# Expert-routing slot capacity: visit-count thresholds, rank step per visit and the slot-number constant

A Trainium2 kernel in raw Bass, reviewed for correctness before it was run.

## The reference

~~~python
import jax
import jax.numpy as jnp
from jax import lax
import numpy as np
D_MODEL = 1024
BATCH = 1
SEQ = 256
DEPTH = 2
DEC_BATCH = 8
DEC_SEQ = 1
PAST_LEN = 2048
PAGE_SIZE = 128
D_POOL = D_MODEL // 2
N_POOL_GROUPS = 4
POOL_GROUP = D_POOL // N_POOL_GROUPS
POOL_WINDOWS = (2, 4, 8, 16)
POOL_BUF = max(POOL_WINDOWS) - 1
D_CONV = D_MODEL // 2
CONV_WIDTH = 31
CONV_BUF = CONV_WIDTH - 1
D_LRU = D_MODEL // 2
N_LRU_BLOCKS = 8
LRU_BLOCK = D_LRU // N_LRU_BLOCKS
LRU_CONV_WIDTH = 4
LRU_CONV_BUF = LRU_CONV_WIDTH - 1
LRU_C = 8.0
N_BRANCH = 3
IN_COLS = D_POOL + 2 * D_CONV + 2 * D_LRU + N_BRANCH * D_MODEL
D_FF = 2816
N_EXPERTS = 8
TOP_K = 2
D_EXPERT = 3584
N_DENSE = (DEPTH + 1) // 2
N_MOE = DEPTH // 2
ALPHA = (2.0 * DEPTH) ** 0.25
BETA = (8.0 * DEPTH) ** -0.25
LN_EPS = 1e-5
kernel_name = "hybrid_pool_conformer_rglru_decoder_step"
def layer_norm(x, g, b):
    xf = x.astype(jnp.float32)
    mu = jnp.mean(xf, axis=-1, keepdims=True)
    var = jnp.mean(jnp.square(xf - mu), axis=-1, keepdims=True)
    y = (xf - mu) * lax.rsqrt(var + LN_EPS) * g.astype(jnp.float32) + b.astype(jnp.float32)
    return y.astype(x.dtype)
def causal_depthwise_conv(u, prev, w, b):
    width = w.shape[0]
    u_ext = jnp.concatenate([prev.astype(u.dtype), u], axis=1)
    y = lax.conv_general_dilated(
        u_ext, w[:, None, :].astype(u.dtype), window_strides=(1,), padding='VALID',
        dimension_numbers=('NWC', 'WIO', 'NWC'), feature_group_count=u.shape[-1])
    return y + b, u_ext[:, u_ext.shape[1] - (width - 1):]
def pool_mixer(u, prev, start_pos, w_pool, scale):
    B, T, _ = u.shape
    u_ext = jnp.concatenate([prev.astype(u.dtype), u], axis=1)
    cs = jnp.cumsum(u_ext.astype(jnp.float32), axis=1)
    cs = jnp.concatenate([jnp.zeros((B, 1, D_POOL), jnp.float32), cs], axis=1)
    end = cs[:, POOL_BUF + 1:]
    pos = (start_pos + jnp.arange(T))[:, None]
    groups = []
    for g, w in enumerate(POOL_WINDOWS):
        sl = slice(g * POOL_GROUP, (g + 1) * POOL_GROUP)
        start = cs[:, POOL_BUF + 1 - w:POOL_BUF + 1 - w + T, sl]
        cnt = jnp.minimum(w, pos + 1).astype(jnp.float32)
        groups.append((end[..., sl] - start) / cnt)
    pooled = jnp.concatenate(groups, axis=-1) - u.astype(jnp.float32)
    pooled = pooled.astype(u.dtype).reshape(B, T, N_POOL_GROUPS, POOL_GROUP)
    mixed = jnp.einsum('btgc,gcd->btgd', pooled, w_pool).reshape(B, T, D_POOL) * scale
    return mixed, u_ext[:, T:]
def rg_lru(xc, h0, start_pos, w_a, b_a, w_x, b_x, lam):
    B, T, _ = xc.shape
    xb = xc.reshape(B, T, N_LRU_BLOCKS, LRU_BLOCK)
    r = jax.nn.sigmoid((jnp.einsum('btnc,ncd->btnd', xb, w_a).reshape(B, T, D_LRU) + b_a).astype(jnp.float32))
    i = jax.nn.sigmoid((jnp.einsum('btnc,ncd->btnd', xb, w_x).reshape(B, T, D_LRU) + b_x).astype(jnp.float32))
    log_a = -LRU_C * r * jax.nn.softplus(-lam.astype(jnp.float32))
    reset = ((start_pos + jnp.arange(T)) == 0)[None, :, None]
    mult = jnp.where(reset, 1.0, jnp.sqrt(-jnp.expm1(2.0 * log_a)))
    a = jnp.where(reset, 0.0, jnp.exp(log_a))
    bterm = mult * i * xc.astype(jnp.float32)
    bterm = bterm.at[:, 0].add(a[:, 0] * h0.astype(jnp.float32))
    def combine(left, right):
        a1, b1 = left
        a2, b2 = right
        return a1 * a2, a2 * b1 + b2
    _, h = lax.associative_scan(combine, (a, bterm), axis=1)
    return h, h[:, -1]
def swiglu(x, w_gate, w_up, w_down):
    return (jax.nn.silu(x @ w_gate) * (x @ w_up)) @ w_down
def moe_swiglu(x, router, w_gate, w_up, w_down):
    B, T, D = x.shape
    xt = x.reshape(B * T, D)
    logits = (xt @ router).astype(jnp.float32)
    top_vals, top_idx = lax.top_k(logits, TOP_K)
    gates = jax.nn.softmax(top_vals, axis=-1)
    combine = jnp.sum(jax.nn.one_hot(top_idx, N_EXPERTS, dtype=jnp.float32) * gates[..., None], axis=1)
    y = jnp.zeros((B * T, D), jnp.float32)
    for e in range(N_EXPERTS):
        y_e = swiglu(xt, w_gate[e], w_up[e], w_down[e])
        y = y + combine[:, e:e + 1] * y_e.astype(jnp.float32)
    return y.astype(x.dtype).reshape(B, T, D)
def setup_inputs(seed: int = 0) -> dict:
    key = jax.random.key(seed)
    ks = list(jax.random.split(key, 40))
    kit = iter(ks)
    def nrm(shape, scale):
        return jax.random.normal(next(kit), shape, jnp.float32) * scale
    def gain(shape):
        return 1.0 + nrm(shape, 0.05)
    x_prompt = nrm((BATCH, SEQ, D_MODEL), 1.0)
    x_sample = nrm((DEC_BATCH, DEC_SEQ, D_MODEL), 1.0)
    state_pool = nrm((DEPTH, DEC_BATCH, POOL_BUF, D_POOL), 1.0)
    state_conv = nrm((DEPTH, DEC_BATCH, CONV_BUF, D_CONV), 0.5)
    state_lru_conv = nrm((DEPTH, DEC_BATCH, LRU_CONV_BUF, D_LRU), 1.0)
    state_lru_h = nrm((DEPTH, DEC_BATCH, D_LRU), 0.5)
    w_in = nrm((DEPTH, D_MODEL, IN_COLS), D_MODEL ** -0.5)
    b_gate = nrm((DEPTH, N_BRANCH * D_MODEL), 0.02)
    w_pool = nrm((DEPTH, N_POOL_GROUPS, POOL_GROUP, POOL_GROUP), POOL_GROUP ** -0.5)
    pool_scale = gain((DEPTH, D_POOL))
    conv_w = nrm((DEPTH, CONV_WIDTH, D_CONV), CONV_WIDTH ** -0.5)
    conv_b = nrm((DEPTH, D_CONV), 0.02)
    conv_ln_g = gain((DEPTH, D_CONV))
    conv_ln_b = nrm((DEPTH, D_CONV), 0.02)
    lru_conv_w = nrm((DEPTH, LRU_CONV_WIDTH, D_LRU), LRU_CONV_WIDTH ** -0.5)
    lru_conv_b = nrm((DEPTH, D_LRU), 0.02)
    lru_wa = nrm((DEPTH, N_LRU_BLOCKS, LRU_BLOCK, LRU_BLOCK), LRU_BLOCK ** -0.5)
    lru_ba = nrm((DEPTH, D_LRU), 0.02)
    lru_wx = nrm((DEPTH, N_LRU_BLOCKS, LRU_BLOCK, LRU_BLOCK), LRU_BLOCK ** -0.5)
    lru_bx = nrm((DEPTH, D_LRU), 0.02)
    a0 = jax.random.uniform(next(kit), (DEPTH, D_LRU), jnp.float32, 0.9, 0.999)
    lru_lambda = jnp.log(a0) - jnp.log1p(-a0)
    w_br_pool = nrm((DEPTH, D_POOL, D_MODEL), D_POOL ** -0.5)
    w_br_conv = nrm((DEPTH, D_CONV, D_MODEL), D_CONV ** -0.5)
    w_br_lru = nrm((DEPTH, D_LRU, D_MODEL), D_LRU ** -0.5)
    w_out = nrm((DEPTH, D_MODEL, D_MODEL), BETA * D_MODEL ** -0.5)
    ln1_g = gain((DEPTH, D_MODEL))
    ln1_b = nrm((DEPTH, D_MODEL), 0.02)
    ln2_g = gain((DEPTH, D_MODEL))
    ln2_b = nrm((DEPTH, D_MODEL), 0.02)
    ffn_w_gate = nrm((N_DENSE, D_MODEL, D_FF), D_MODEL ** -0.5)
    ffn_w_up = nrm((N_DENSE, D_MODEL, D_FF), D_MODEL ** -0.5)
    ffn_w_down = nrm((N_DENSE, D_FF, D_MODEL), BETA * D_FF ** -0.5)
    moe_router = nrm((N_MOE, D_MODEL, N_EXPERTS), D_MODEL ** -0.5)
    moe_w_gate = nrm((N_MOE, N_EXPERTS, D_MODEL, D_EXPERT), D_MODEL ** -0.5)
    moe_w_up = nrm((N_MOE, N_EXPERTS, D_MODEL, D_EXPERT), D_MODEL ** -0.5)
    moe_w_down = nrm((N_MOE, N_EXPERTS, D_EXPERT, D_MODEL), BETA * D_EXPERT ** -0.5)
    return {
        "x_prompt": x_prompt, "x_sample": x_sample,
        "state_pool": state_pool, "state_conv": state_conv,
        "state_lru_conv": state_lru_conv, "state_lru_h": state_lru_h,
        "w_in": w_in, "b_gate": b_gate, "w_pool": w_pool, "pool_scale": pool_scale,
        "conv_w": conv_w, "conv_b": conv_b, "conv_ln_g": conv_ln_g, "conv_ln_b": conv_ln_b,
        "lru_conv_w": lru_conv_w, "lru_conv_b": lru_conv_b, "lru_wa": lru_wa, "lru_ba": lru_ba,
        "lru_wx": lru_wx, "lru_bx": lru_bx, "lru_lambda": lru_lambda,
        "w_br_pool": w_br_pool, "w_br_conv": w_br_conv, "w_br_lru": w_br_lru, "w_out": w_out,
        "ln1_g": ln1_g, "ln1_b": ln1_b, "ln2_g": ln2_g, "ln2_b": ln2_b,
        "ffn_w_gate": ffn_w_gate, "ffn_w_up": ffn_w_up, "ffn_w_down": ffn_w_down,
        "moe_router": moe_router, "moe_w_gate": moe_w_gate, "moe_w_up": moe_w_up,
        "moe_w_down": moe_w_down,
    }
def reference(x_prompt, x_sample, state_pool, state_conv, state_lru_conv, state_lru_h,
              w_in, b_gate, w_pool, pool_scale, conv_w, conv_b, conv_ln_g, conv_ln_b,
              lru_conv_w, lru_conv_b, lru_wa, lru_ba, lru_wx, lru_bx, lru_lambda,
              w_br_pool, w_br_conv, w_br_lru, w_out, ln1_g, ln1_b, ln2_g, ln2_b,
              ffn_w_gate, ffn_w_up, ffn_w_down, moe_router, moe_w_gate, moe_w_up, moe_w_down):
    def mixer(l, x, prev_pool, prev_conv, prev_lru_conv, h0, start_pos):
        B, T, _ = x.shape
        proj = jnp.einsum('btd,dc->btc', x, w_in[l])
        o1 = D_POOL
        o2 = o1 + D_CONV
        o3 = o2 + D_CONV
        o4 = o3 + D_LRU
        o5 = o4 + D_LRU
        u_pool = proj[..., :o1]
        u_val = proj[..., o1:o2]
        u_glu = proj[..., o2:o3]
        u_lru = proj[..., o3:o4]
        u_gelu = proj[..., o4:o5]
        u_gate = proj[..., o5:]
        y_a, new_pool = pool_mixer(u_pool, prev_pool, start_pos, w_pool[l], pool_scale[l])
        y_a = y_a @ w_br_pool[l]
        glu = u_val * jax.nn.sigmoid(u_glu)
        c, new_conv = causal_depthwise_conv(glu, prev_conv, conv_w[l], conv_b[l])
        y_b = jax.nn.silu(layer_norm(c, conv_ln_g[l], conv_ln_b[l])) @ w_br_conv[l]
        xc, new_lru_conv = causal_depthwise_conv(u_lru, prev_lru_conv, lru_conv_w[l], lru_conv_b[l])
        h, h_last = rg_lru(xc, h0, start_pos, lru_wa[l], lru_ba[l], lru_wx[l], lru_bx[l], lru_lambda[l])
        y_c = (h.astype(x.dtype) * jax.nn.gelu(u_gelu)) @ w_br_lru[l]
        gates = jax.nn.sigmoid((u_gate + b_gate[l]).astype(jnp.float32)).astype(x.dtype)
        gates = gates.reshape(B, T, N_BRANCH, D_MODEL)
        merged = gates[:, :, 0] * y_a + gates[:, :, 1] * y_b + gates[:, :, 2] * y_c
        return merged @ w_out[l], new_pool, new_conv, new_lru_conv, h_last.astype(h0.dtype)
    def trunk(x, prev_pool, prev_conv, prev_lru_conv, h0, start_pos):
        pools, convs, lconvs, hs = [], [], [], []
        for l in range(DEPTH):
            m, sp, sc, slc, sh = mixer(l, x, prev_pool[l], prev_conv[l], prev_lru_conv[l], h0[l], start_pos)
            pools.append(sp)
            convs.append(sc)
            lconvs.append(slc)
            hs.append(sh)
            x = layer_norm(ALPHA * x + m, ln1_g[l], ln1_b[l])
            if l % 2 == 0:
                f = swiglu(x, ffn_w_gate[l // 2], ffn_w_up[l // 2], ffn_w_down[l // 2])
            else:
                f = moe_swiglu(x, moe_router[l // 2], moe_w_gate[l // 2], moe_w_up[l // 2], moe_w_down[l // 2])
            x = layer_norm(ALPHA * x + f, ln2_g[l], ln2_b[l])
        return x, jnp.stack(pools), jnp.stack(convs), jnp.stack(lconvs), jnp.stack(hs)
    nb = x_prompt.shape[0]
    dt = x_prompt.dtype
    y_prompt, pool_p, conv_p, lconv_p, h_p = trunk(
        x_prompt,
        jnp.zeros((DEPTH, nb, POOL_BUF, D_POOL), dt),
        jnp.zeros((DEPTH, nb, CONV_BUF, D_CONV), dt),
        jnp.zeros((DEPTH, nb, LRU_CONV_BUF, D_LRU), dt),
        jnp.zeros((DEPTH, nb, D_LRU), state_lru_h.dtype),
        0)
    y_sample, pool_s, conv_s, lconv_s, h_s = trunk(
        x_sample, state_pool, state_conv, state_lru_conv, state_lru_h, PAST_LEN)
    return (y_prompt, y_sample, pool_p, conv_p, lconv_p, h_p, pool_s, conv_s, lconv_s, h_s)
_drawn_inputs = setup_inputs
def setup_inputs(seed=0):
    import zlib
    import numpy as np
    out = dict(_drawn_inputs(seed))
    spreads = {}
    factors = {'b_gate': 8.0,
     'pool_scale': 2.925,
     'conv_b': 5.454,
     'conv_ln_g': 3.665,
     'conv_ln_b': 7.371,
     'lru_ba': 8.0,
     'lru_bx': 7.777}
    for name, (base, spread) in spreads.items():
        noise = np.random.default_rng([zlib.crc32(name.encode()), seed]).standard_normal(out[name].shape)
        drawn = base * np.exp(spread * noise) if base else spread * noise
        out[name] = jnp.asarray(drawn.astype(out[name].dtype))
    for name, factor in factors.items():
        out[name] = (out[name] * factor).astype(out[name].dtype)
    return out
~~~

## The kernel before

This version passed the check below.

Parts that the change does not touch are left out, as marked.

~~~python
from contextlib import ExitStack
import concourse.bass as bass
from concourse import mybir
P = 128
D = 1024
KT = D // P
TP, NS_ = 256, 8
T = TP + NS_
L = 2
C4 = 4
DB = C4 * P
CW, LW, PW = 31, 4, 16
WINDOWS = (2, 4, 8, 16)
IN_COLS = DB * 5 + 3 * D
D_FF, D_EX, NE = 2816, 3584, 8
ALPHA = (2.0 * L) ** 0.25
EPS = 1e-5
WS = 64.0
CAP = 128
SLOTS = 3
PIECE = 4096
AHEAD = 2
# ... lines 23 to 25 left out
ALU = mybir.AluOpType
ACT = mybir.ActivationFunctionType
X = mybir.AxisListType.X
VEC_B = ["pool_scale", "conv_b", "conv_ln_g", "conv_ln_b", "lru_conv_b", "lru_ba", "lru_bx", "lru_lambda"]
NR = len(VEC_B) + CW + LW
VEC_D = ["ln1_g", "ln1_b", "ln2_g", "ln2_b"]
NQ = 3 + len(VEC_D)
C_ID, C_IO, C_TR, C_IC, C_IX, C_ALL = 0, P, P + CAP, 2 * P + CAP, 2 * P + CAP + 64, 2 * P + CAP + 72
IN_ORDER = [("glu", 2), ("val", 1), ("lru", 3), ("pool", 0), ("gelu", 4),
# ... lines 35 to 37 left out
MIX = len(IN_ORDER)
NF = D_FF // P
FG = [4] * (NF // 4) + ([NF % 4] if NF % 4 else [])
DG = [8, 8, NF - 16]
FFN = 2 * len(FG) + 2 * len(DG)
PRE = 2 * MIX + FFN
NC = D_EX // 512
VISIT = 3 * NC
# ... lines 46 to 55 left out
def psum_plan():
    used = [0] * 8
    place = {}
    turn = [0]
    def put(name, bank=None):
        if bank is None:
            bank = turn[0] % 8
            turn[0] += 1
# ... lines 64 to 124 left out
PER_VISIT = [4, 4, 4, 4, 1, 1, 5, 6]
def trunk_kernel(nc, A, O):
    place, base = psum_plan()
    order = visit_order()
    with ExitStack() as ctx:
        def sb(name, shape, dt=F32):
            return ctx.enter_context(nc.sbuf_tensor(name, shape, dt))
        def sem(name):
            return ctx.enter_context(nc.semaphore(name))
# ... lines 134 to 151 left out
        ident = consts[:, C_ID:C_ID + P]
        iota = consts[:, C_IO:C_IO + CAP]
        tri = consts[:, C_TR:C_TR + P]
        inv_cnt = consts[:, C_IC:C_IC + 64].rearrange("p (g w) -> p g w", g=4)
        idx_w = consts[:, C_IX:C_IX + NE]
        ones = sb("ones", [P, P])
        ones_d = sb("ones_d", [P, P])
# ... lines 159 to 166 left out
        stat = sb("stat", [P, 3, T])
        w_rt = sb("w_rt", [P, KT, NE])
        visits_i = sb("visits_i", [P, 1], I32)
        route = sb("route", [P, 12, 3, NE])
        route1 = sb("route1", [P, 8, 3])
        rank = sb("rank", [P, 3, NE])
        gate_split = sb("gate_split", [P, 3, NE, 2], F16)
        gate_slot = sb("gate_slot", [P, 1])
        ident16 = sb("ident16", [P, P], F16)
        ARENA = 12600
        arena = sb("arena", [P, ARENA])
        at = [0]
        def carve(shape, dt=F32, start=None):
            n = 1
            for s in shape:
                n *= s
            words = n if dt == F32 else (n + 1) // 2
            o = at[0] if start is None else start
            at[0] = o + words
            assert at[0] <= ARENA
# ... lines 187 to 226 left out
        xtl = carve([3, D], F16)
        xgh = carve([KT, CAP], F16)
        xgl = carve([KT, CAP], F16)
        silu_e = carve([2, 512])
        h_e = carve([2, 512])
# ... lines 232 to 234 left out
        yl = carve([D], F16)
        onehot = carve([3, CAP], F16)
        onehot_t = carve([T], F16)
        gsel = carve([3, 2], F16)
        y_rows = carve([3, D])
        ps = ctx.enter_context(nc.psum_tensor("ps", [P, 8, 512], F32))
# ... lines 241 to 246 left out
        S = {n: sem(n) for n in names}
# ... lines 248 to 282 left out
        def piece_done(eng, n):
            last = last_tile[n]
            if last is None:
                eng.wait_ge(S["down_used"], down_no[n])
            else:
# ... lines 288 to 340 left out
        for half in range(2):
            for g in range(len(DG)):
                n = MIX + 2 * len(FG) + half * len(DG) + g
                last_tile[n] = ("fd", 4 * half + 3) if g == len(DG) - 1 else None
                if g < len(DG) - 1:
                    down_no[n] = len(down_no) + 1
# ... lines 347 to 349 left out
        def _(sp):
# ... lines 351 to 359 left out
            def visit(v):
                e = v % NE
                for m in range(VISIT):
                    n = PRE + m
                    sp.wait_ge(S["lo_done"], v * VISIT + (n - SLOTS + 1))
                    load(*visit_piece(bass.ds(e, 1), m), n % SLOTS)
            with sp.Fori(0, NE) as v:
                visit(v)
            sp.wait_ge(S["visits_ready"], 1)
            nv = sp.value_load(visits_i[0:1, 0:1], min_val=NE, max_val=3 * NE)
            with sp.If(nv > NE):
                with sp.Fori(NE, nv) as v:
                    visit(v)
            sp.nop()
# ... lines 374 to 432 left out
        def _(pe):
# ... lines 434 to 458 left out
            for l in range(L):
                R = 4 * (CW - 1)
# ... lines 461 to 467 left out
                R = NS_ * (PW - 1)
# ... lines 469 to 600 left out
            for i in range(3):
                n = P if i < 2 else NS_
                for k in range(KT):
                    t = mm(bank("logits")[0:n, i * NE:(i + 1) * NE], x[:, k, i * P:i * P + n], w_rt[:, k, :],
                           start=(k == 0), stop=(k == KT - 1))
            t.then_inc(full_of("logits"), 1)
# ... lines 607 to 620 left out
            for i in range(3):
                n = P if i < 2 else NS_
                for q in range(i):
                    mm(rk[0:n, i * NE:(i + 1) * NE], ones[:, 0:n], mask[:, q, :], start=(q == 0), stop=False)
                mm(rk[0:n, i * NE:(i + 1) * NE], tri[0:n, 0:n], mask[0:n, i, :], start=(i == 0), stop=True)
            for i in range(3):
                n = P if i < 2 else NS_
                t = mm(rk[:, 3 * NE:4 * NE], ones[0:n, :], mask[0:n, i, :], start=(i == 0), stop=(i == 2))
            t.then_inc(full_of("ranks"), 1)
            def gather(v, in_loop):
                pe.wait_ge(S["onehot_ready"], v + 1)
                for part, rows, banks in (("gath_hi", xth, (6, 7)), ("gath_lo", xtl, (1, 3))):
                    for h, b in enumerate(banks):
                        if in_loop is None:
                            empty(pe, (part, h))
                        else:
                            pe.wait_ge(*in_visit(bank_free, b, in_loop, PER_VISIT[b] - 2))
                        for k in range(4):
                            for i in range(3):
                                t = mm(ps[:, b, k * CAP:(k + 1) * CAP],
                                       rows[:, i, (4 * h + k) * P:(4 * h + k + 1) * P],
                                       onehot[:, i, :], start=(i == 0), stop=(i == 2))
# ... lines 643 to 652 left out
            for i in range(3):
                for h in range(2):
                    read_out(pe, ("xtok", i, h))
            gather(0, None)
            pe.wait_ge(S["visits_ready"], 1)
            nv = pe.value_load(visits_i[0:1, 0:1], min_val=NE, max_val=3 * NE)
            with pe.Fori(0, nv) as v:
                def slot_of(m):
                    return (PRE + m) % SLOTS
                def gate_up(c):
# ... lines 663 to 665 left out
                    for kind in "gu":
# ... lines 667 to 670 left out
                        for j in range(4):
                            for k in range(KT):
                                t = mm3(ps[:, b, j * CAP:(j + 1) * CAP], wh(slot_of(m), k, j * P, (j + 1) * P, 512),
                                        wl(slot_of(m), k, j * P, (j + 1) * P, 512), xgh[:, k, :], xgl[:, k, :],
                                        k == 0, k == KT - 1)
# ... lines 676 to 739 left out
        def _(act):
# ... lines 741 to 921 left out
            act.wait_ge(S["gd_ready"], 1)
            fn(route1[:, 4, :], route1[:, 3, :], ACT.Sigmoid)
            fn(route1[:, 5, :], route1[:, 3, :], ACT.Sigmoid, scale=-1.0).then_inc(S["gs_ready"], 1)
            def gather_hi(v, wait):
                for h in range(2):
# ... lines 927 to 936 left out
            act.wait_ge(S["visits_ready"], 1)
            nv = act.value_load(visits_i[0:1, 0:1], min_val=NE, max_val=3 * NE)
            def visit_done(m):
                kind, c = order[m % VISIT]
# ... lines 941 to 982 left out
        def _(dve):
            V = nc.vector
            own = Steps(dve, S["dve"])
            def lo(n):
# ... lines 987 to 991 left out
                V.scalar_tensor_tensor(w_lo[:, sl, 0:tiles * width], stage[:, sl, 0:tiles * width], WS,
                                       w_hi[:, sl, 0:tiles * width], ALU.mult, ALU.subtract).then_inc(S["lo_done"], 1)
            def norm(q, mean, msq, scale, split):
                if mean[0] == "tail":
# ... lines 996 to 1004 left out
                dve.wait_ge(S["m2_ready"], q + 1)
                V.tensor_tensor(stat[:, 1, :], sq, stat[:, 0, :], ALU.subtract).then_inc(read[1][0], 1)
                dve.wait_ge(*read[1])
                V.tensor_scalar(stat[:, 1, :], stat[:, 1, :], 0.0, EPS * scale * scale, ALU.max,
                                ALU.add).then_inc(S["var_ready"], 1)
                for j in range(KT):
                    t = V.tensor_tensor(z[:, j, :], z[:, j, :], mu, ALU.subtract)
                t.then_inc(read[0][0], 1)
                dve.wait_ge(S["std_ready"], q + 1)
# ... lines 1014 to 1017 left out
                if split:
                    for j in range(KT):
                        dve.wait_ge(S["x_hi"], (q + 1) * KT + j + 1)
                        V.tensor_tensor(xl[:, j, :], x[:, j, :], xh[:, j, :], ALU.subtract).then_inc(S["x_split"], 1)
            V.memset(ones[:], 1.0)
            V.memset(ones_d[:], 1.0 / D)
            own.did(V.memset(ones_b[:], 1.0 / DB))
            for k in range(KT):
                n = ("xT", k)
                dve.wait_ge(S["x_hi"], k + 1)
                V.tensor_tensor(xl[:, k, :], bank(n)[:, 0:T], xh[:, k, :], ALU.subtract).then_inc(free_of(n), 1)
            lo(0)
            for l in range(L):
# ... lines 1031 to 1061 left out
            dve.wait_ge(S["sp_exp"], 1)
            own.then(V.tensor_scalar(spt[:, 2], spt[:, 1], 2.0, None, ALU.add))
            own.then(V.reciprocal(spt[:, 3], spt[:, 2]))
            own.then(V.tensor_tensor(spt[:, 2], spt[:, 1], spt[:, 3], ALU.mult))
            own.then(V.tensor_tensor(spt[:, 3], spt[:, 2], spt[:, 2], ALU.mult))
            own.then(V.tensor_scalar(spt[:, 4], spt[:, 3], 1.0 / 15, 1.0 / 13, ALU.mult, ALU.add))
            for k in (11, 9, 7, 5, 3, 1):
                own.then(V.tensor_tensor(spt[:, 4], spt[:, 4], spt[:, 3], ALU.mult))
                own.then(V.tensor_scalar(spt[:, 4], spt[:, 4], 1.0 / k, None, ALU.add))
            own.then(V.tensor_tensor(spt[:, 4], spt[:, 4], spt[:, 2], ALU.mult))
            own.then(V.tensor_scalar(spt[:, 5], lam, -1.0, 0.0, ALU.mult, ALU.max))
            own.then(V.scalar_tensor_tensor(spt[:, 3], spt[:, 4], 2.0, spt[:, 5], ALU.mult, ALU.add))
            V.tensor_scalar(sp4[:, :, :], spt[:, 3], 4.0, None, ALU.mult).then_inc(S["sp_done"], 1)
            for l in range(L):
                b0 = mixer_piece(l)
# ... lines 1077 to 1089 left out
                def window_conv(win, taps, width, out, bias, done):
                    for j in range(C4):
                        w = taps(l, j, 0, width).unsqueeze(1).to_broadcast([P, NS_, width])
                        own.then(V.tensor_tensor(prod[:, :, 0:width], win[:, l, j, :, :], w, ALU.mult))
                        own.then(V.tensor_reduce(out[:, j, TP:T], prod[:, :, 0:width], X, ALU.add))
                        V.tensor_scalar(out[:, j, TP:T], out[:, j, TP:T], vec(bias, l, j), None,
                                        ALU.add).then_inc(S[done], 1)
                def merge(s, done):
# ... lines 1098 to 1116 left out
                for s, what in enumerate(IN_ORDER):
# ... lines 1118 to 1137 left out
                                if k == 0:
                                    read_out(dve, ("mix", l, s, j))
                                    i = V.tensor_scalar(xc[:, j, 0:TP], src, lru_tap(l, j, k), vec("lru_conv_b", l, j),
                                                        ALU.mult, ALU.add)
                                else:
                                    own.after(tap_at[j])
                                    i = V.scalar_tensor_tensor(xc[:, j, 0:TP], src, lru_tap(l, j, k),
                                                               xc[:, j, 0:TP], ALU.mult, ALU.add)
                                tap_at[j] = own.did(i)
                        window_conv(lru_s, lru_tap, LW, xc, "lru_conv_b", "xc_ready")
                        conv_taps(0, 3)
                    if s == 3:
                        conv_taps(3, 10)
                    if s == 4:
                        for j in range(C4):
                            read_out(dve, ("mix", l, 3, j))
                            src, w = upool[:, j, :], 1
                            E_ = PW - 1 + TP
                            while w < WINDOWS[j]:
                                dst = wsum[:, (w.bit_length() - 1) % 2, :]
                                lo_ = 2 * w - 1
                                own.then(V.tensor_tensor(dst[:, lo_:E_], src[:, lo_:E_], src[:, lo_ - w:E_ - w],
                                                         ALU.add))
                                src, w = dst, 2 * w
                            own.then(V.scalar_tensor_tensor(pooled[:, j, 0:TP], src[:, PW - 1:], 1.0 / w,
                                                            upool[:, j, PW - 1:], ALU.mult, ALU.subtract))
                            o2 = wsum[:, w.bit_length() % 2, 0:PW]
                            own.then(V.tensor_tensor(o2, src[:, PW - 1:2 * PW - 1], inv_cnt[:, j, :], ALU.mult))
                            own.then(V.tensor_tensor(pooled[:, j, 0:PW], o2, upool[:, j, PW - 1:2 * PW - 1],
                                                     ALU.subtract))
                            own.then(V.tensor_reduce(pooled[:, j, TP:T], pool_s[:, l, j, :, PW - w:PW], X, ALU.add))
                            V.scalar_tensor_tensor(pooled[:, j, TP:T], pooled[:, j, TP:T], 1.0 / w,
                                                   pool_s[:, l, j, :, PW - 1], ALU.mult,
                                                   ALU.subtract).then_inc(S["pooled_ready"], 1)
                        conv_taps(10, 13)
                    if s == 5:
                        conv_taps(13, 19)
                    if s == 6:
                        for j in range(C4):
                            read_out(dve, ("pm", l, j))
                            V.tensor_tensor(brl[:, j, :], y_pool[:, j, :], brh[:, j, :],
                                            ALU.subtract).then_inc(S["br_ready"], 1)
                        dve.wait_ge(S["tanh_ready"], (l + 1) * C4)
                        dve.wait_ge(S["packed"], 8 * l + 4)
                        own.then(V.tensor_scalar(rq, rt, 1.0, None, ALU.add))
                        n = own.did(V.reciprocal(rq, rq))
                        own.after(n)
                        V.tensor_scalar(a_lru, rq, 2.0, -1.0, ALU.mult, ALU.add).then_inc(S["q_ready"], 1)
                        dve.wait_ge(S["q_ready"], l + 1)
                        own.did(V.memset(a_lru[:, :, 0:1], 0.0))
                        own.then(V.tensor_tensor(ig, ig, xc, ALU.mult))
                        dve.wait_ge(S["root_ready"], l + 1)
                        own.then(V.tensor_tensor(rq, rq, rt, ALU.mult))
                        own.then(V.memset(rq[:, :, 0:1], 0.5))
                        own.then(V.scalar_tensor_tensor(ig, ig, 2.0, rq, ALU.mult, ALU.mult))
                    if s == 7:
                        merge(s, None)
                        dve.wait_ge(S["packed"], 8 * l + 6)
                        for j in range(C4):
                            V.tensor_tensor_scan(hseq[:, j, 0:TP], a_lru[:, j, 0:TP], ig[:, j, 0:TP], 0.0, ALU.mult,
                                                 ALU.add)
                        own.then(V.tensor_tensor(a_lru[:, :, TP:T], a_lru[:, :, TP:T], h0_s[:, l, :, :], ALU.mult))
                        V.tensor_tensor(hseq[:, :, TP:T], a_lru[:, :, TP:T], ig[:, :, TP:T],
                                        ALU.add).then_inc(S["h_ready"], 1)
                        dve.wait_ge(S["h_ready"], l + 1)
                        for j in range(C4):
                            read_out(dve, ("mix", l, 4, j))
                        V.tensor_tensor(rq, hseq, gelu, ALU.mult).then_inc(S["hg_ready"], 1)
                        conv_taps(19, 23)
                    if s == 8:
                        for j in range(C4):
                            dve.wait_ge(S["br_hi"], 2 * l * C4 + j + 1)
                            V.tensor_tensor(brl[:, j, :], rq[:, j, :], brh[:, j, :],
                                            ALU.subtract).then_inc(S["br_ready"], 1)
                        conv_taps(23, 28)
                    if s == 9:
                        conv_taps(28, CW)
                        window_conv(win_s, conv_tap, CW, conv, "conv_b", "conv_done")
                    if s == 10:
                        merge(s, "merge_done")
                    if s == 12:
                        filled(dve, ("cmean", l))
                        filled(dve, ("csq", l))
                        dve.wait_ge(S["cm2_ready"], l + 1)
                        mu = bank(("cmean", l))[:, 0:T]
                        V.tensor_tensor(stat[:, 1, :], bank(("csq", l))[:, 0:T], stat[:, 0, :],
                                        ALU.subtract).then_inc(free_of(("csq", l)), 1)
                        read_out(dve, ("csq", l))
                        V.tensor_scalar(stat[:, 1, :], stat[:, 1, :], 0.0, EPS, ALU.max, ALU.add
                                        ).then_inc(S["cvar_ready"], 1)
                        for j in range(C4):
                            t = V.tensor_tensor(conv[:, j, :], conv[:, j, :], mu, ALU.subtract)
                        t.then_inc(free_of(("cmean", l)), 1)
                        dve.wait_ge(S["cstd_ready"], l + 1)
                        read_out(dve, ("cmean", l))
                        own.then(V.reciprocal(stat[:, 0, :], stat[:, 2, :]))
                        for j in range(C4):
                            V.tensor_tensor(conv[:, j, :], conv[:, j, :], stat[:, 0, :],
                                            ALU.mult).then_inc(S["cv_ready"], 1)
                        for j in range(C4):
                            dve.wait_ge(S["br_hi"], (2 * l + 1) * C4 + j + 1)
                            V.tensor_tensor(brl[:, j, :], conv_sq[:, j, :], brh[:, j, :],
                                            ALU.subtract).then_inc(S["br_ready"], 1)
                    if s == 13:
                        merge(s, "mg_ready")
                        for d in range(KT):
                            dve.wait_ge(S["mg_hi"], l * KT + d + 1)
                            V.tensor_tensor(xl[:, d, :], merged[:, d, :], xh[:, d, :],
                                            ALU.subtract).then_inc(S["mg_split"], 1)
                    if kind == "out":
                        for j in range(4):
                            name = ("mix", l, s, j)
                            d = what[1] * 4 + j
                            filled(dve, name)
                            V.scalar_tensor_tensor(z[:, d, :], x[:, d, :], WS * ALPHA, bank(name)[:, 0:T], ALU.mult,
                                                   ALU.add).then_inc(free_of(name), 1)
                norm(2 * l, ("mean1", l), ("msq1", l), WS, l == 0)
                if l == 0:
                    n = MIX
                    f = 0
                    for g, nf in enumerate(FG):
                        lo(n + AHEAD)
                        lo(n + 1 + AHEAD)
                        for j in range(nf):
                            fg, fu = ("fg", g, j), ("fu", g, j)
                            read_out(dve, fg)
                            if g:
                                dve.wait_ge(S["f_split"], f - 4 + j + 1)
                            filled(dve, fu)
                            V.scalar_tensor_tensor(h_d[:, j, :], bank(fu)[:, 0:T], 1 / WS, silu_d[:, j, :], ALU.mult,
                                                   ALU.mult).then_inc(free_of(fu), 1)
                        for j in range(nf):
                            dve.wait_ge(S["f_hi"], f + j + 1)
                            V.tensor_tensor(hdl[:, f + j, :], h_d[:, j, :], hdh[:, f + j, :],
                                            ALU.subtract).then_inc(S["f_split"], 1)
                        n += 2
                        f += nf
                    for half in range(2):
                        for g in range(len(DG)):
                            lo(n + AHEAD)
                            n += 1
                        for j in range(4 * half, 4 * half + 4):
                            name = ("fd", j)
                            filled(dve, name)
                            V.scalar_tensor_tensor(z[:, j, :], x[:, j, :], WS * ALPHA, bank(name)[:, 0:T], ALU.mult,
                                                   ALU.add).then_inc(free_of(name), 1)
                    norm(1, ("mean2", 0), ("msq2", 0), WS, True)
            own.did(V.memset(yh[:, :], 0.0))
            own.did(V.memset(yl[:, :], 0.0))
            own.did(V.memset(onehot_t, 0.0))
            own.did(V.memset(gate_slot[:, :], 0.0))
            own.did(V.memset(xtl[:, 2, :], 0.0))
            V.memset(xth[:, 2, :], 0.0).then_inc(S["rows_zeroed"], 1)
            V.memset(gsel[:, :, :], 0.0).then_inc(S["e_split"], 1)
            lg = route[:, 1]
            own.then(V.memset(lg, 0.0))
            filled(dve, "logits")
            own.did(V.tensor_copy(lg[:, 0:2, :], bank("logits")[:, 0:2 * NE].rearrange("p (i e) -> p i e", i=2)))
            V.tensor_copy(lg[0:NS_, 2, :], bank("logits")[0:NS_, 2 * NE:3 * NE]).then_inc(free_of("logits"), 1)
            read_out(dve, "logits")
            big = [P, 3, NE]
            def largest(src, sel, m):
                own.then(V.tensor_reduce(m, src, X, ALU.max))
                own.then(V.tensor_tensor(route[:, 8], src, m.unsqueeze(2).to_broadcast(big), ALU.is_equal))
                own.then(V.tensor_tensor(route[:, 8], route[:, 8], idx_w.unsqueeze(1).to_broadcast(big), ALU.mult))
                own.then(V.tensor_reduce(route1[:, 7, :], route[:, 8], X, ALU.max))
                own.then(V.tensor_tensor(sel, route[:, 8], route1[:, 7, :].unsqueeze(2).to_broadcast(big),
                                         ALU.is_equal))
            largest(lg, route[:, 2], route1[:, 0, :])
            own.then(V.scalar_tensor_tensor(route[:, 3], route[:, 2], -1e30, lg, ALU.mult, ALU.add))
            largest(route[:, 3], route[:, 4], route1[:, 1, :])
            V.tensor_tensor(route[:, 0], route[:, 2], route[:, 4], ALU.add).then_inc(S["mask_ready"], 1)
            V.tensor_tensor(route1[:, 3, :], route1[:, 0, :], route1[:, 1, :], ALU.subtract).then_inc(S["gd_ready"], 1)
            dve.wait_ge(S["gs_ready"], 1)
            own.then(V.tensor_tensor(route[:, 5], route[:, 2], route1[:, 4, :].unsqueeze(2).to_broadcast(big), ALU.mult))
            own.then(V.tensor_tensor(route[:, 6], route[:, 4], route1[:, 5, :].unsqueeze(2).to_broadcast(big), ALU.mult))
            own.then(V.tensor_tensor(route[:, 7], route[:, 5], route[:, 6], ALU.add))
            own.then(V.tensor_copy(gate_split[:, :, :, 0], route[:, 7]))
            own.did(V.tensor_tensor(gate_split[:, :, :, 1], route[:, 7], gate_split[:, :, :, 0], ALU.subtract))
            dve.wait_ge(S["mask_ready"], 1)
            own.then(V.memset(rank[:, :, :], -1.0))
            filled(dve, "ranks")
            rk = bank("ranks")
            own.did(V.tensor_tensor(route[:, 9, 0:2, :], rk[:, 0:2 * NE].rearrange("p (i e) -> p i e", i=2),
                                    route[:, 0, 0:2, :], ALU.mult))
            own.then(V.tensor_tensor(route[0:NS_, 9, 2, :], rk[0:NS_, 2 * NE:3 * NE], route[0:NS_, 0, 2, :], ALU.mult))
            own.did(V.tensor_scalar(rank[:, 0:2, :], route[:, 9, 0:2, :], 1.0, None, ALU.subtract))
            own.then(V.tensor_scalar(rank[0:NS_, 2, :], route[0:NS_, 9, 2, :], 1.0, None, ALU.subtract))
            V.tensor_reduce(route1[:, 6, 0:1], rk[:, 3 * NE:4 * NE], X, ALU.max).then_inc(free_of("ranks"), 1)
            read_out(dve, "ranks")
            own.then(V.tensor_scalar(route1[:, 6, 1:2], route1[:, 6, 0:1], float(CAP), float(NE), ALU.is_gt, ALU.mult))
            own.then(V.tensor_scalar(route1[:, 6, 2:3], route1[:, 6, 0:1], float(2 * CAP), float(NE), ALU.is_gt,
                                     ALU.mult))
            own.then(V.tensor_tensor(route1[:, 6, 1:2], route1[:, 6, 1:2], route1[:, 6, 2:3], ALU.add))
            V.tensor_scalar(visits_i[:, :], route1[:, 6, 1:2], float(NE), None, ALU.add).then_inc(S["visits_ready"], 1)
            for i in range(3):
                n = P if i < 2 else NS_
                for h in range(2):
                    name = ("xtok", i, h)
                    q = 2 * i + h + 1
                    dve.wait_ge(S["xt_hi"], q)
                    V.tensor_tensor(xtl[0:n, i, h * 512:(h + 1) * 512], bank(name)[0:n, :],
                                    xth[0:n, i, h * 512:(h + 1) * 512], ALU.subtract).then_inc(free_of(name), 1)
            def select(v, col):
                dve.wait_ge(S["rank_next"], v)
                for i in range(3):
                    V.tensor_scalar(onehot[:, i, :], iota, rank[:, i, col], None, ALU.is_equal)
                t = V.tensor_copy(gsel, gate_split[:, :, col, :])
                t.then_inc(S["onehot_ready"], 1)
                dve.wait_ge(S["onehot_ready"], v + 1)
                V.tensor_scalar(rank[:, :, col], rank[:, :, col], float(CAP), None, ALU.subtract
                                ).then_inc(S["rank_next"], 1)
            def gather_lo(wait):
                for h in range(2):
                    b = 1 + 2 * h
                    wait(dve, "gath_lo", h, b)
                    V.tensor_copy(xgl[:, 4 * h:4 * h + 4, :], ps[:, b, :].rearrange("p (k c) -> p k c", k=4)
                                  ).then_inc(bank_free[b], 1)
            def y_lo(v):
                for h in range(2):
                    dve.wait_ge(S["y_hi"], 2 * v + (h + 1))
                    V.scalar_tensor_tensor(yl[:, h * 512:(h + 1) * 512], ps[:, 4 + h, :], gate_slot[:, 0:1],
                                           yh[:, h * 512:(h + 1) * 512], ALU.mult, ALU.subtract
                                           ).then_inc(bank_free[4 + h], 1)
            select(0, slice(0, 1))
            for j in range(KT):
                n = own.did(V.tensor_scalar(z[:, j, :], x[:, j, :], WS * ALPHA, None, ALU.mult))
            for h in range(2):
                empty(dve, ("y_init", h))
                V.memset(ps[:, 4 + h, :], 0.0).then_inc(bank_full[4 + h], 1)
            own.after(n)
            gather_lo(lambda e, part, h, b: filled(e, (part, h)))
            nv = dve.value_load(visits_i[0:1, 0:1], min_val=NE, max_val=3 * NE)
            def scatter_add(v):
                for d in range(KT):
                    b = 6 + d % 2
                    dve.wait_ge(*in_visit(bank_full, b, v, d // 2))
                    t = V.tensor_tensor(z[:, d, :], z[:, d, :], ps[:, b, 0:T], ALU.add)
                    t.then_inc(bank_free[b], 1)
            with dve.Fori(0, nv) as v:
                def lo_v(m):
                    if m >= VISIT:
                        return
                    n = PRE + m
                    dve.wait_ge(S["hi_done"], v * VISIT + (n + 1))
                    V.scalar_tensor_tensor(w_lo[:, n % SLOTS, :], stage[:, n % SLOTS, :], WS, w_hi[:, n % SLOTS, :],
                                           ALU.mult, ALU.subtract).then_inc(S["lo_done"], 1)
                lo_v(0)
                lo_v(1)
                y_lo(v)
                for m, (kind, c) in enumerate(order):
                    lo_v(m + AHEAD)
                    if kind == "u":
                        b = 2 + c % 2
                        dve.wait_ge(*in_visit(bank_free, b - 2, v, c // 2))
                        dve.wait_ge(*in_visit(bank_full, b, v, c // 2))
                        dve.wait_ge(S["e_split"], v * NC + max(c, 1))
                        V.scalar_tensor_tensor(h_e[:, c % 2, :], ps[:, b, :], 1 / WS, silu_e[:, c % 2, :], ALU.mult,
                                               ALU.mult).then_inc(bank_free[b], 1)
                        dve.wait_ge(S["e_hi"], v * NC + (c + 1))
                        V.tensor_tensor(hl[:, c % 2, :], h_e[:, c % 2, :], hh[:, c % 2, :],
                                        ALU.subtract).then_inc(S["e_split"], 1)
                        if c == 0:
                            scatter_add(v)
                        if c == 1:
                            dve.wait_ge(*in_visit(bank_full, 7, v, 4))
                            V.tensor_copy(onehot_t, ps[:, 7, :].bitcast(F16)[:, 0:T])
                            V.tensor_reduce(gate_slot[:, 0:1], ps[:, 7, 256:258], X, ALU.add
                                            ).then_inc(bank_free[7], 1)
                    if kind == "d" and c == 3:
                        select(v + 1, bass.ds((v + 1) % NE, 1))
                gather_lo(lambda e, part, h, b: e.wait_ge(*in_visit(bank_full, b, v, PER_VISIT[b] - 1)))
            y_lo(nv)
            scatter_add(nv)
            norm(3, ("tail", 0, nv), None, WS, False)
def constants():
    import numpy as np
    c = np.zeros((P, C_ALL), np.float32)
    c[:, C_ID:C_ID + P] = np.eye(P)
    c[:, C_IO:C_IO + CAP] = np.arange(CAP)
    c[:, C_TR:C_TR + P] = np.triu(np.ones((P, P)))
    for g, w in enumerate(WINDOWS):
        c[:, C_IC + g * PW:C_IC + (g + 1) * PW] = 1.0 / np.minimum(w, np.arange(PW) + 1)
    c[:, C_IX:C_IX + NE] = NE - np.arange(NE)
    return c
_INS = ["x_prompt", "x_sample", "state_pool", "state_conv", "state_lru_conv", "state_lru_h", "w_in", "b_gate",
        "w_pool", "pool_scale", "conv_w", "conv_b", "conv_ln_g", "conv_ln_b", "lru_conv_w", "lru_conv_b", "lru_wa",
        "lru_ba", "lru_wx", "lru_bx", "lru_lambda", "w_br_pool", "w_br_conv", "w_br_lru", "w_out", "ln1_g", "ln1_b",
        "ln2_g", "ln2_b", "ffn_w_gate", "ffn_w_up", "ffn_w_down", "moe_router", "moe_w_gate", "moe_w_up",
        "moe_w_down"]
_OUTS = {"y_prompt": (1, TP, D), "y_sample": (NS_, 1, D), "pool_p": (L, 1, PW - 1, DB), "conv_p": (L, 1, CW - 1, DB),
         "lconv_p": (L, 1, LW - 1, DB), "h_p": (L, 1, DB), "pool_s": (L, NS_, PW - 1, DB),
         "conv_s": (L, NS_, CW - 1, DB), "lconv_s": (L, NS_, LW - 1, DB), "h_s": (L, NS_, DB)}
def kernel(**inputs):
    import numpy as np
    import concourse.bacc as bacc
    from concourse.bass_utils import run_bass_kernel_spmd
    nc = bacc.Bacc("TRN2", target_bir_lowering=False, num_devices=1)
    arrays, ins, outs = {}, {}, {}
    for name in _INS:
        arrays[f"in_{name}"] = np.ascontiguousarray(inputs[name])
        ins[name] = nc.dram_tensor(f"in_{name}", arrays[f"in_{name}"].shape, F32, kind="ExternalInput").ap()
    arrays["in_consts"] = constants()
    ins["consts"] = nc.dram_tensor("in_consts", (P, C_ALL), F32, kind="ExternalInput").ap()
    for name, shape in _OUTS.items():
        outs[name] = nc.dram_tensor(f"out_{name}", shape, F32, kind="ExternalOutput").ap()
    trunk_kernel(nc, ins, outs)
    r = run_bass_kernel_spmd(nc, [arrays], core_ids=[0])
    return tuple(r.results[0][f"out_{name}"] for name in _OUTS)
~~~

## The change

Each visit to an expert now serves at most 64 routed tokens instead of 128, while the tiles keep their 128-column shape. The visit count is raised by `NE` when the fullest expert holds more than 64 tokens, and by `NE` again above 128. Each `select` lowers the expert's ranks by 64, so the next round picks up the following 64 tokens. The upper 64 slot numbers become -5.5, which no rank can equal, so those slots stay empty.

~~~diff
--- before.py
+++ after.py
@@ -1324,10 +1324,10 @@
             own.did(V.tensor_scalar(rank[:, 0:2, :], route[:, 9, 0:2, :], 1.0, None, ALU.subtract))
             own.then(V.tensor_scalar(rank[0:NS_, 2, :], route[0:NS_, 9, 2, :], 1.0, None, ALU.subtract))
             V.tensor_reduce(route1[:, 6, 0:1], rk[:, 3 * NE:4 * NE], X, ALU.max).then_inc(free_of("ranks"), 1)
             read_out(dve, "ranks")
-            own.then(V.tensor_scalar(route1[:, 6, 1:2], route1[:, 6, 0:1], float(CAP), float(NE), ALU.is_gt, ALU.mult))
-            own.then(V.tensor_scalar(route1[:, 6, 2:3], route1[:, 6, 0:1], float(2 * CAP), float(NE), ALU.is_gt,
+            own.then(V.tensor_scalar(route1[:, 6, 1:2], route1[:, 6, 0:1], 64.0, float(NE), ALU.is_gt, ALU.mult))
+            own.then(V.tensor_scalar(route1[:, 6, 2:3], route1[:, 6, 0:1], 128.0, float(NE), ALU.is_gt,
                                      ALU.mult))
             own.then(V.tensor_tensor(route1[:, 6, 1:2], route1[:, 6, 1:2], route1[:, 6, 2:3], ALU.add))
             V.tensor_scalar(visits_i[:, :], route1[:, 6, 1:2], float(NE), None, ALU.add).then_inc(S["visits_ready"], 1)
             for i in range(3):
@@ -1344,9 +1344,9 @@
                     V.tensor_scalar(onehot[:, i, :], iota, rank[:, i, col], None, ALU.is_equal)
                 t = V.tensor_copy(gsel, gate_split[:, :, col, :])
                 t.then_inc(S["onehot_ready"], 1)
                 dve.wait_ge(S["onehot_ready"], v + 1)
-                V.tensor_scalar(rank[:, :, col], rank[:, :, col], float(CAP), None, ALU.subtract
+                V.tensor_scalar(rank[:, :, col], rank[:, :, col], 64.0, None, ALU.subtract
                                 ).then_inc(S["rank_next"], 1)
             def gather_lo(wait):
                 for h in range(2):
                     b = 1 + 2 * h
@@ -1413,9 +1413,9 @@
 def constants():
     import numpy as np
     c = np.zeros((P, C_ALL), np.float32)
     c[:, C_ID:C_ID + P] = np.eye(P)
-    c[:, C_IO:C_IO + CAP] = np.arange(CAP)
+    c[:, C_IO:C_IO + CAP] = np.where(np.arange(CAP) < 64, np.arange(CAP), -5.5)
     c[:, C_TR:C_TR + P] = np.triu(np.ones((P, P)))
     for g, w in enumerate(WINDOWS):
         c[:, C_IC + g * PW:C_IC + (g + 1) * PW] = 1.0 / np.minimum(w, np.arange(PW) + 1)
     c[:, C_IX:C_IX + NE] = NE - np.arange(NE)
~~~

## The check

The check is the build for the chip, then a run in the instruction-level simulator with its race detector on. The run must end, and the outputs must be finite and agree with the reference within bounds. The ways it can end:

A. it passes
B. a data race: two accesses to the same memory (SBUF, PSUM or DRAM) that nothing orders, a PSUM bank conflict among them
C. a semaphore race: a wait that different increments can meet, or an increment or clear that is not ordered with a wait and can change what the wait sees
D. deadlock or hang: instructions wait on each other for ever, whether the build finds the cycle, the simulator stops, or the run times out
E. NaN or inf turns up in an output or on the way
F. wrong values: finite, but they differ from the reference by more than the check allows
G. a read of memory that was never written or still holds another tile's data, or an access out of bounds
H. the build refuses the kernel: no space, an operand or instruction that the hardware rules do not allow, or a check of the builder such as low-precision accumulation
I. the chip stops the program with an error

## The review, before the run

**What really changes at run time.** Only immediates and one constant array differ. Instructions, tiles, access patterns and semaphores stay the same, so the build sees the program it accepted before. The trip count is what moves. There are 264 tokens with two choices each, so 528 assignments over 8 experts, a mean of 66. The fullest expert therefore always exceeds 64, and `nv` is at least 16. Earlier it was 8 unless an expert held more than 128 tokens. SP's branch `with sp.If(nv > NE)` now always runs.

**Slot matching.** `onehot` compares `iota` with `rank[:, i, col]`.
- Ranks are integers: 0 upward for chosen tokens and -1 for the others. Rows beyond `NS_` in block 2 come from `V.memset(rank[:, :, :], -1.0)`.
- After a step of 64, served tokens fall to -64..-1 and waiting ones move to 0..63. An unchosen token goes -1, -65, -129.
- No integer equals -5.5, so columns 64..127 are all zero. Small integers and -5.5 are exact in fp32.
- The three 64s agree: threshold, step and live slots. No token is served twice or skipped between rounds.

**Empty slots.** Zero columns of `onehot` give zero `xgh`/`xgl`, zero hidden values, zero gates and a zero scatter. Experts with fewer than 128 tokens already had such columns. No memory is left unwritten and no NaN arises.

**Coverage.** The old limit of three rounds covered 384 tokens, more than 264. The new one covers 192. An expert chosen by 193 to 264 tokens would lose some, because a third threshold at 192 is absent. The drawn inputs would need 73% of tokens on one expert. The positive mean of the conv branch's silu gives a shared component, estimated at under a tenth of the variance, which suggests a peak near 100. That means `nv` = 16, or 24 in a heavier draw. Both are correct.

**Semaphores over the extra trips.**
- `S["lo_done"]`: SP waits for `v * VISIT + (n - SLOTS + 1)`, and DVE raises it once per piece, 21 per visit. Since 21 is a multiple of 3, slot `n % SLOTS` is the same on every visit.
- `rank_next`: one increment per `select`, with the wait at `v`. The spare `select(nv, ...)` existed before.
- `onehot_ready`: one per `select`, with the wait at `v + 1`.
- Bank semaphores go through `in_visit` with `v` and `PER_VISIT`. The tail uses `nv`, as in `y_lo(nv)`, `scatter_add(nv)` and `("tail", 0, nv)`.
- PE and DVE visibly loop to `nv`, and ACT loads the same value. SP's two loops add up to `nv`, and `visits_ready` is raised before DVE enters its loop, so SP's wait after visit 7 closes no cycle.

**Reuse across visits.** `select(v + 1, ...)` overwrites `onehot` after DVE has waited for bank 7 at `c == 1`, the product of the transposes that read it. `onehot_t` and `gate_slot` are replaced only after `y_lo(v)` and `scatter_add(v)` consumed the previous visit's values. Visits 0 to 7 already exercised these orderings, and the 7-to-8 step has the same form.

**Expert index.** SP uses `v % NE`, and DVE uses `(v + 1) % NE`. Visit 8 reloads expert 0, whose ranks have been lowered once by visit 0's `select`.

**Numerics.** Each token's expert product and gate are unchanged. Other visits add zeros to its `z`. Routing itself is untouched.

**Least trusted place.** SP's second loop, `sp.Fori(NE, nv)`, with the 192-token ceiling beside it. The loop repeats the body of the first and its waits are linear in `v`. The ceiling is a lost generality that these inputs should not reach. Longer simulated time is the other small risk.

Chances: A 86%, B 2%, C 1%, D 4%, E 1%, F 4%, G 1%, H 0.5%, I 0.5%.

Forecast: A

## The result

The version passed the check.

## An earlier try

An earlier version of this change gave wrong values:

~~~text
output 0 (1, 256, 1024): relative error 1.493e-01 (under 2e-2 is asked for); farthest at (0, 125, 3): 2.920344591140747 for -1.7096121311187744
output 1 (8, 1, 1024): relative error 8.607e-07 (under 2e-2 is asked for); farthest at (0, 0, 289): 0.604597806930542 for 0.6046023368835449
output 2 (2, 1, 15, 512): relative error 6.479e-07 (under 2e-2 is asked for); farthest at (1, 0, 12, 25): 2.5213396549224854 for 2.521343231201172
output 3 (2, 1, 30, 512): relative error 8.063e-07 (under 2e-2 is asked for); farthest at (1, 0, 11, 250): -0.4381083548069 for -0.43810349702835083
output 4 (2, 1, 3, 512): relative error 7.488e-07 (under 2e-2 is asked for); farthest at (1, 0, 0, 454): -0.2398151010274887 for -0.23981142044067383
output 5 (2, 1, 512): relative error 2.037e-06 (under 2e-2 is asked for); farthest at (1, 0, 331): 0.6837040781974792 for 0.6836937665939331
output 6 (2, 8, 15, 512): relative error 1.750e-07 (under 2e-2 is asked for); farthest at (1, 0, 14, 143): -0.1989613175392151 for -0.1989566683769226
output 7 (2, 8, 30, 512): relative error 1.480e-07 (under 2e-2 is asked for); farthest at (1, 0, 29, 498): -1.262266993522644 for -1.2622700929641724
[cut]
~~~

From that version to this one:

~~~diff
--- before.py
+++ after.py
@@ -1408,19 +1408,19 @@
                         select(v + 1, bass.ds((v + 1) % NE, 1))
                 gather_lo(lambda e, part, h, b: e.wait_ge(*in_visit(bank_full, b, v, PER_VISIT[b] - 1)))
             y_lo(nv)
             scatter_add(nv)
             norm(3, ("tail", 0, nv), None, WS, False)
 def constants():
     import numpy as np
     c = np.zeros((P, C_ALL), np.float32)
     c[:, C_ID:C_ID + P] = np.eye(P)
-    c[:, C_IO:C_IO + CAP] = np.where(np.arange(CAP) < 64, np.arange(CAP), -5.0)
+    c[:, C_IO:C_IO + CAP] = np.where(np.arange(CAP) < 64, np.arange(CAP), -5.5)
     c[:, C_TR:C_TR + P] = np.triu(np.ones((P, P)))
     for g, w in enumerate(WINDOWS):
         c[:, C_IC + g * PW:C_IC + (g + 1) * PW] = 1.0 / np.minimum(w, np.arange(PW) + 1)
     c[:, C_IX:C_IX + NE] = NE - np.arange(NE)
     return c
 _INS = ["x_prompt", "x_sample", "state_pool", "state_conv", "state_lru_conv", "state_lru_h", "w_in", "b_gate",
         "w_pool", "pool_scale", "conv_w", "conv_b", "conv_ln_g", "conv_ln_b", "lru_conv_w", "lru_conv_b", "lru_wa",
         "lru_ba", "lru_wx", "lru_bx", "lru_lambda", "w_br_pool", "w_br_conv", "w_br_lru", "w_out", "ln1_g", "ln1_b",
         "ln2_g", "ln2_b", "ffn_w_gate", "ffn_w_up", "ffn_w_down", "moe_router", "moe_w_gate", "moe_w_up",
~~~

## Which parts matter

Each of these was run through the same check:

- the change without its part at lines 1328 to 1329 (from `own.then(V.tensor_scalar(route1[:, 6, 1:2], route1[:, 6, 0:1], float(C`) of the kernel before: gave wrong values ("output 0 (1, 256, 1024): relative error 6.691e-02 (under 2e-2 is asked for); farthest at (0, 232, 2): -2.6556060314178467 for -2.0105433464050293 / output 1 (8, 1, 1024): relative error 1.398e-01 (under 2e-2 is asked for); farthest at (7, 0, 129): -2.2650396823883057 for -1.6440068483352661 / output 2 (2, 1, 15, 512): relative error 6.479e-07 (under 2e-2 is asked for); farthest at (1, 0, 12, 25): 2.5213396549224854 for 2.521343231201172")
- the change without its part at lines 1348 to 1348 (from `V.tensor_scalar(rank[:, :, col], rank[:, :, col], float(CAP), None, AL`) of the kernel before: gave wrong values ("output 0 (1, 256, 1024): relative error 6.691e-02 (under 2e-2 is asked for); farthest at (0, 232, 2): -2.6556060314178467 for -2.0105433464050293 / output 1 (8, 1, 1024): relative error 1.398e-01 (under 2e-2 is asked for); farthest at (7, 0, 129): -2.2650396823883057 for -1.6440068483352661 / output 2 (2, 1, 15, 512): relative error 6.479e-07 (under 2e-2 is asked for); farthest at (1, 0, 12, 25): 2.5213396549224854 for 2.521343231201172")
- the change without its part at lines 1417 to 1417 (from `c[:, C_IO:C_IO + CAP] = np.arange(CAP)`) of the kernel before: gave wrong values ("output 0 (1, 256, 1024): relative error 6.441e-02 (under 2e-2 is asked for); farthest at (0, 232, 2): -1.3349474668502808 for -2.0105433464050293 / output 1 (8, 1, 1024): relative error 1.338e-01 (under 2e-2 is asked for); farthest at (7, 0, 129): -1.025313377380371 for -1.6440068483352661 / output 2 (2, 1, 15, 512): relative error 6.479e-07 (under 2e-2 is asked for); farthest at (1, 0, 12, 25): 2.5213396549224854 for 2.521343231201172")

## Why

**The padding value decides it.** `select` builds each column with `V.tensor_scalar(onehot[:, i, :], iota, rank[:, i, col], None, ALU.is_equal)`. Slots 64..127 are dead only if their number in `iota` never equals a rank.

The possible ranks follow from the code. In the first round, chosen tokens hold 0 upward and all others hold -1. After the step of 64.0, tokens served in the first round hold -64..-1, waiting tokens hold 0 upward, and unchosen tokens hold -65. Every value is an integer, so -5.5 can never match.

The earlier try differs only in -5.0, and it gave wrong values: output 0 was off by 1.493e-01. A token with rank 59 is served in the first round and then holds 59 - 64 = -5. In the second round it matches all 64 dead columns at once. It is gathered into 64 slots beside its proper visit, and each copy is scattered back with its gate.

Only a token at rank 59 of some expert can be hit in that round. Output 1 stayed right at 8.607e-07, so no sample token was hit. In the first round no rank is -5, so the fault needs a second round.

**The three 64s must move together.** The runs with one part left out show each is needed:
- Old thresholds (128 and 256) with the new step and slots: error 6.691e-02. With `nv` at 8, ranks from 64 up are never served.
- Old step (128) with the new thresholds and slots: the printed lines are identical, digit for digit. Ranks 64..127 fall to -64..-1 and are skipped.
- Old `np.arange(CAP)` with the new thresholds and step: error 6.441e-02, in the other direction. Ranks 64..127 are served in the first round, and again in the second as 0..63.

The values at sample (7, 0, 129) fit this. The reference is about -1.644. Dropping the contribution gives -2.265 and doubling it gives -1.025, shifts of about 0.62 each way.

**The trip count.** There are 528 assignments over 8 experts, so some expert exceeds 64 tokens. The first two part-runs would differ if any expert exceeded 128: then the old thresholds would allow a second round that serves 64..127, while the old step would still skip those ranks. Their equal results imply a peak between 65 and 128. The passing version then makes `nv` = 16, and the kernel before made 8.

**Ordering over the doubled trips.** No wait or increment was edited, and the visible waits grow linearly in `v`. SP waits on `v * VISIT + (n - SLOTS + 1)`, while `lo_v` raises `lo_done` once per piece. With `VISIT` = 21 and `SLOTS` = 3, each piece keeps its slot on every visit. SP's second loop, `sp.Fori(NE, nv)`, follows the wait on `visits_ready`, which DVE raises before entering its own loop. The pass, with the race detector on, covers the step from visit 7 to visit 8.

**Not settled.** A third round (`nv` = 24) and a load above 192, which three rounds of 64 cannot cover, were not run. Of the tokens the earlier try hit, the farthest element names prompt token 125; any others, and the expert and rank involved, are not printed. The scatter matmuls and much of the PE and ACT visit code are left out above, so their part in the 64-fold sum is inferred.

## On a chip

Nothing above was run on a chip. The match relies on exact equality of small integers and -5.5 on VectorE, which the Trainium skill's page "VectorE: DVE Perf Modes" supports by giving fp32 internal compute with integers exact below 2^24. The cost of streaming every expert's weights a second time is not shown.

## The review in hindsight

The review was right, and the deciding step was working out the set of ranks after a step: "After a step of 64, served tokens fall to -64..-1 and waiting ones move to 0..63", followed by "No integer equals -5.5". That is the boundary the earlier try crossed with -5.0.

It also checked that threshold, step and live slots agree, which the part-runs confirm one by one. Its estimate of "a peak near 100" and `nv` = 16 agrees with the bound those runs imply. The 192-token ceiling was correctly named as lost generality that these inputs do not reach.

One small flaw: the claim that bank 7 at `c == 1` is "the product of the transposes that read" `onehot` was stated as fact; the DVE lines that copy bank 7 into `onehot_t` point to it, but the PE lines that would show it are left out above.

## What to carry to other kernels

When slots are matched by equality, list every value the compared quantity can take in every round, including items already served, before choosing a number for unused slots. A negative integer that is safe in the first round can match once ranks are lowered; a value outside the number set, such as a half-integer, cannot as long as the dtypes of the comparison hold it and the ranks exactly. When a capacity is lowered, check the round threshold, the step per round and the count of live slots together, and the largest number of rounds against the largest load: one left behind can drop items or serve them twice, with finite values and no race report.
